# A change to a kernel

A Trainium2 kernel in raw Bass. Each change is traced through the code before it is run; then its result is given, and at the end why.

## The inputs

From the reference program:

~~~python
D_MODEL = 1024
BATCH = 1
SEQ = 256
DEPTH = 2
GRID_W = 64
CTX_LEN = 256
N_HEADS = 8
Q_LORA = 256
KV_LORA = 128
QK_NOPE = 64
QK_ROPE = 32
V_HEAD = 64
ATT_WIDTH = N_HEADS * V_HEAD
ATT_SCALE = (QK_NOPE + QK_ROPE) ** -0.5
ROPE_BASE = 10000.0
Q_BLOCK = 128
FOURIER_WIDTH = 256
POOL_WINDOWS = (2, 4, 8, 16)
POOL_GROUP = 64
POOL_WIDTH = POOL_GROUP * len(POOL_WINDOWS)
N_BRANCH = 3
IN_WIDTH = Q_LORA + KV_LORA + QK_ROPE + FOURIER_WIDTH + POOL_WIDTH + N_BRANCH * D_MODEL
SPLITS = (Q_LORA, Q_LORA + KV_LORA, Q_LORA + KV_LORA + QK_ROPE,
          Q_LORA + KV_LORA + QK_ROPE + FOURIER_WIDTH,
          Q_LORA + KV_LORA + QK_ROPE + FOURIER_WIDTH + POOL_WIDTH)
PEER_HEADS = 8
N_KEYS = 128
N_EXPERTS = N_KEYS * N_KEYS
PEER_QDIM = 256
PEER_TOPK = 16
TOKEN_BLOCK = 128
EPS = 1e-6
N_A_LAYERS = DEPTH // 2
N_B_LAYERS = DEPTH - N_A_LAYERS
D_FF = ((8 * D_MODEL // 3) + 127) // 128 * 128
CONV_WIDTH = 31
HEAD_DIM = 128
N_HEADS_2 = D_MODEL // HEAD_DIM
def setup_inputs(seed=0):
    out = dict(first_inputs(seed))
    for name, value in second_inputs(seed + 1).items():
        if name != "x":
            out[name + "_2"] = value
    return out
def setup_inputs(seed=0):
    import zlib
    import numpy as np
    out = dict(_drawn_inputs(seed))
    spreads = {}
    factors = {'norm1_g': 4.396,
     'norm2_g': 3.109,
     'b_gate': 8.0,
     'q_norm_g': 8.0,
     'kv_norm_g': 8.0,
     'pool_scale': 5.797,
     'ffn_norm_post_2': 3.587,
     'mix_norm_pre_2': 2.995,
     'mix_norm_post_2': 2.841,
     'kv_norm_2': 4.578}
    for name, (base, spread) in spreads.items():
        noise = np.random.default_rng([zlib.crc32(name.encode()), seed]).standard_normal(out[name].shape)
        drawn = base * np.exp(spread * noise) if base else spread * noise
        out[name] = __import__('jax').numpy.asarray(drawn.astype(out[name].dtype))
    for name, factor in factors.items():
        out[name] = (out[name] * factor).astype(out[name].dtype)
    return out
~~~

## The kernel

This version passes the check below. Parts that the changes do not touch are left out, as marked.

~~~python
from contextlib import ExitStack
import numpy as np
import concourse.bass as bass
from concourse import mybir
P = 128
D = 1024
KT = D // P
TOK = 256
TT = TOK // P
EPS = 1e-6
H = 8
NOPE, ROPE, VH = 64, 32, 64
# ... lines 13 to 15 left out
WA = QLORA + KVLORA + ROPE
# ... lines 17 to 22 left out
GROUPS = P // GROUP
# ... lines 24 to 33 left out
GELU_A = 0.044715
RUNS = {"c0": (1, 0), "x0": (0, 0), "x1": (0, 1), "c1": (1, 1)}
GATHERS = [(r, t) for r in ("x0", "c0", "x1") for t in range(TT)]
GATHER_NO = {g: n for n, g in enumerate(GATHERS)}
JOINED = (1, 2, 3, 5)
SUM_AT = 6
# ... lines 40 to 53 stand in the diff
RANKS = [(0, 8, 1, 9, 2, 3, 10, 4, 5, 6, 7, 11), (0, 1, 2, 3, 8, 4, 5, 6, 7, 9)]
def set_mark(t, n):
    return len(SETS[0]) * t + n + 1
def scoring(r):
    return [[("take", r)], [("pq", r, 0)], [("pq", r, 1)], [("pq", r, 2)], routes(r, 0, (0, 8))]
def begin(r, slots):
    slots[0] += [("pq", r, 3), ("pq", r, 4)] + routes(r, 0, (1,))
    slots[1] += [("pq", r, 5)] + routes(r, 0, (9,)) + [("pq", r, c) for c in (6, 7, 8)]
    ranks = routes(r, 0, RANKS[0][4:])
    for n, take in ((2, 1), (3, 1), (4, 2), (5, 2), (6, 2), (7, 1), (8, 1), (9, 1), (10, 1), (11, 1), (12, 2), (13, 1)):
        slots[n] += ranks[0:take]
        ranks = ranks[take:]
    assert not ranks
def during(r, slots):
    out = []
    for t in range(TT):
        n, mine = 0, slots[t * 2 * GROUPS:(t + 1) * 2 * GROUPS]
        while n < GROUPS:
# ... lines 72 to 75 left out
            out.append(("gather", r, t, n, m, mine[2 * n], mine[2 * n + 1]))
            n = m
        if (r, t) == ("x1", 0):
            out.append(("fb", r, t))
        out.append(("fin", r, t))
    return out
def beside_x0():
    slots = [[] for _ in range(2 * TT * GROUPS)]
    def place(n, st, step=1):
        for i, s in enumerate(st):
# ... lines 86 to 99 stand in the diff
    while at < 64:
        take = 2 if at % 2 == 0 else 1
        slots[at] += ranks[0:take]
        ranks = ranks[take:]
        at += 1
    return slots, ranks
def beside_c0(late):
    slots = [[] for _ in range(2 * TT * GROUPS)]
    def place(n, st, step=1):
        for i, s in enumerate(st):
            slots[n + i * step].extend(s if isinstance(s, list) else [s])
    place(0, late)
    at = len(late)
    for n, st in enumerate(routes("c0", 1, RANKS[1])):
# ... lines 114 to 122 stand in the diff
def beside_x1():
    slots = [[] for _ in range(2 * TT * GROUPS)]
    begin("x1", slots)
    for n, st in enumerate(routes("x1", 1, RANKS[1][0:5])):
        slots[14 + n + n // 2].append(st)
    for n, st in enumerate(routes("x1", 1, RANKS[1][5:])):
        slots[32 + n + n // 2].append(st)
    for n, st in enumerate([("final", 0), ("pre", "f0", 0), ("hT2", "f0", 0), ("fb", "x1", 1)] + [("upper",), ("lower",)] * AHEAD):
        slots[48 + 2 * n].append(st)
    return slots
def flat(pieces):
    return [st for p in pieces for st in p]
def interleave(a, b):
    out, k = [], 0
    for n, st in enumerate(a):
        out.append(st)
        while k < (n + 1) * len(b) // len(a):
            out.append(b[k])
            k += 1
    return out
def mods(l, ccs):
    return [("mod", l, cc) for cc in ccs]
# ... lines 145 to 151 stand in the diff
    mix = [fine[n] + fine[n + 1] for n in range(0, 20, 2)] + fine[20:]
    o += flat([x + y for x, y in zip(mix, m)] + scoring("x0"))
    assert len(mix) == len(m)
    slots, late = beside_x0()
    o += during("x0", slots) + during("c0", beside_c0(late))
    k = keys_stages("c1")
    o += k + flat(heads("x1") + mixing("x1") + scoring("x1"))
    return o + during("x1", beside_x1()) + [("final", 1)]
# ... lines 160 to 171 left out
BLOCKS = ["f0", "cv", "f1", "f2", "at", "f3"]
def block_stages(tag):
    return {"f": [("gu", tag), ("dn", tag)], "c": [("cin",), ("ln",), ("cout",)], "a": [("qkv",), ("moba",), ("ao",)]}[tag[0]]
def seam(tag, then):
    if not tag:
        return [("pre", then, 1), ("hT2", then, 1)]
    if not then:
        return [("post", tag, t) for t in range(TT)]
    return [("post", tag, 0), ("pre", then, 0), ("upper",), ("post", tag, 1), ("hT2", then, 0), ("pre", then, 1), ("hT2", then, 1), ("lower",)]
# ... lines 181 to 184 left out
NORMS = [("final", 0), ("pre", "f0", 0), ("final", 1)] + [st for st in ORDER2 if st[0] in ("pre", "post")]
SS2_AT = {st: 2 * n for n, st in enumerate(NORMS)}
X2_AT = {st: 2 * n for n, st in enumerate([st for st in NORMS if st[0] != "pre"])}
H2_AT, _h = {}, 0
for _st in NORMS:
    if _st[0] == "pre":
        H2_AT[_st] = _h
        _h += 4 if _st[1] == "at" else 2
def x2_before(tag, t):
    n = BLOCKS.index(tag)
    return X2_AT["post", BLOCKS[n - 1], t] if n else X2_AT["final", t]
# ... lines 196 to 210 left out
MARKS = {
    "h": (2, ["c0", "x0", "x1", "c1"]),
    "ckn": (2, ["c0", "x0", "x1", "c1"]),
    "krr": (2, ["c0", "x0", "x1", "c1"]),
    "cqn": (2, ["x0", "c0", "x1"]),
    "qr": (2, ["x0", "x1"]),
    "nmax": (16, ["x0", "c0", "x1"]),
    "pn": (16, ["x0", "c0", "x1"]),
    "mixT": (4, ["x0", "c0", "x1"]),
    "resid": (4, ["x0", "c0", "x1"]),
    "mixBC": (4, ["x1"]),
    "topd": (6, ["x0", "c0", "x1"]),
    "route": (6, ["x0", "c0", "x1"]),
    "fin": (2, ["x0", "c0", "x1"]),
    "ss": (4, ["c0", "x0", "x1", "c1"]),
    "kvss": (2, ["c0", "x0", "x1", "c1"]),
    "qss": (2, ["x0", "c0", "x1"]),
    "tope": (6, ["x0", "c0", "x1"]),
}
def mark_base(name, run):
    per, runs = MARKS[name]
    return per * runs.index(run)
def chunks_of(st):
# ... lines 234 to 240 stand in the diff
        return [("wA", (l, st[2]), 4 * WA)]
    if name == "kv":
        return [("wukv", (l,), D)] if st[2] == 2 else []
    if name == "zF":
        return [("wZ", (l, st[2]), SLOT_W)]
    if name == "four":
# ... lines 247 to 249 left out
    if name == "gate":
# ... lines 251 to 253 left out
    if name == "ybc":
        return [("wO", (l, st[2], slice(None), slice(SLOT_W // 2, SLOT_W)), SLOT_W // 2)]
    if name == "gpre":
# ... lines 257 to 266 left out
    for st in STAGES:
# ... lines 268 to 270 left out
def chunk_slots(count):
    wide, slots, last, used = first_chunks(), [], {}, {}
    for n in range(count):
        s = n % (SLOTS + ROW_SLOTS) if n < wide else min(range(SLOTS), key=lambda m: last[m])
        slots.append((s, used.get(s, 0), last.get(s)))
        last[s], used[s] = n, used.get(s, 0) + 1
    return slots
def build(nc, A, out):
# ... lines 279 to 291 left out
    with ctx:
        x = [sb("x_in", [P, TT, D]), sb("x_ctx", [P, TT, D])]
        h = [sb("h_in", [P, TT, D]), sb("h_ctx", [P, TT, D])]
        hT = sb("hT", [P, KT, TOK])
# ... lines 296 to 298 left out
        amul, junk = keysT[:, 0:D], keysT[:, D:2 * D]
        mb = sb("mb", [P, D])
        wring = sb("wring", [P, SLOTS, SLOT_W])
        rows = sb("rows", [P, GROUP, D])
        zA = [sb("zA_in", [P, TT, WA]), sb("zA_ctx", [P, TT, WA])]
# ... lines 304 to 318 left out
        ss = sb("ss", [P, 8])
# ... lines 320 to 338 left out
        at = [0]
# ... lines 340 to 346 left out
        at[0] = 2 * 1536
        sg = part(3 * 512).rearrange("p (j n) -> p j n", j=3)
        mtmp = part(512)
        at[0] = 0
        mixT = part(KT * TOK).rearrange("p (k n) -> p k n", k=KT)
        at[0] = 3072 + 2048
# ... lines 353 to 358 left out
        at[0] = 3072 + 2048
# ... lines 360 to 364 left out
        at[0] = 0
# ... lines 366 to 372 left out
        fa, fb, ia, ib = (part(P) for _ in range(4))
# ... lines 374 to 399 left out
        at[0] = 0
# ... lines 401 to 403 left out
        at[0] = 0
# ... lines 405 to 419 left out
        at[0] = KT * TOK
# ... lines 421 to 442 left out
        mark = {n: sem(n) for n in MARKS}
# ... lines 444 to 469 left out
        slots = chunk_slots(len(plan))
# ... lines 471 to 473 left out
        def at_mark(eng, name, run, n):
            eng.wait_ge(mark[name], mark_base(name, run) + n)
# ... lines 476 to 480 left out
        def release(ins, key):
            ins.then_inc(bank_free[job_bank[key]], 1)
        def taken(eng, run, banks):
            for b in banks:
                eng.wait_ge(bank_free[b], taken_at[run if run == "x1" else "x0", b])
        def norm_mark(run, k, n):
            firsts = {"c0": 0, "x0": 1, "x1": 4, "c1": 5}
            return (firsts[run] if k == 0 else {"x0": 2, "c0": 3, "x1": 6}[run]) * 2 + n
# ... lines 489 to 507 left out
        def _(pe):
# ... lines 509 to 528 left out
            def chunk():
                n = chunk_no[0]
                chunk_no[0] += 1
                s, no, _ = slots[n]
# ... lines 533 to 537 left out
            def bcast(key, run, j, half):
                s, l = RUNS[run]
                cc = 2 * j + half
                at_evac(pe, ("mod", l, cc))
# ... lines 542 to 546 left out
            def mod(l, cc):
# ... lines 548 to 557 left out
                        qd = 32 * n
                        last = pe.matmul(ps[qd:qd + 2, UPB, :], cvec[:, k, :], w[:, n * 512:(n + 1) * 512],
                                         start=(k == 0), stop=(k == KT - 1), tile_position=(0, qd))
                ended(last, ("mod", l, a, pair))
                if pair == 3:
                    for n in range(4):
# ... lines 564 to 572 stand in the diff
            def hT_(run, k):
                s = RUNS[run][0]
                hT_now[0] = (run, k)
                for a in range(2):
                    for t in range(TT):
                        if k == 2:
                            pass
                        elif t == 0:
                            pe.wait_ge(mark["h"], norm_mark(run, k, a + 1))
                        else:
                            at_evac(pe, ("bh", run, k, a))
                        b = job(("hT", run, k, t, a))
                        for j in range(4):
                            last = pe.transpose(b[:, j * P:(j + 1) * P], h[s][:, t, (4 * a + j) * P:(4 * a + j + 1) * P], ident[:, :])
                        ended(last, ("hT", run, k, t, a))
            def hT_ready():
                for t in range(TT):
                    for a in range(2):
                        at_evac(pe, ("hT", *hT_now[0], t, a))
# ... lines 592 to 603 left out
            def zA_(run, c):
                hT_ready()
                token_major([("zA", run, t) for t in range(TT)], hT, WA, c)
            def kv(run, step):
# ... lines 608 to 613 left out
                elif step == 2:
                    w = chunk()
                    at_evac(pe, ("ckT", run))
                    for t in range(TT):
                        for half in range(2):
                            key = ("kv", run, t, half)
# ... lines 620 to 631 left out
            def zF(run, c):
# ... lines 633 to 635 left out
            def four(run, step):
# ... lines 637 to 673 left out
            def q_(run, step):
# ... lines 675 to 705 left out
            def att(run, i):
# ... lines 707 to 751 left out
            def gpre(run, dp, j):
# ... lines 753 to 761 left out
            def gate(run, dp, part_):
# ... lines 763 to 784 left out
            def ybc(run, dp):
# ... lines 786 to 789 left out
            def out_(run, half, c):
# ... lines 791 to 794 left out
            def pq(run, c):
                if c == 0:
                    hT_ready()
                if c == 1:
                    pe.wait_ge(ld_keys, 16 * (["x0", "c0", "x1"].index(run) + 1))
# ... lines 800 to 866 left out
            def fb(run, t):
# ... lines 868 to 897 left out
            def hT2(tag, t):
                for gi, src in enumerate([h[1], h[0]] if tag == "at" else [h[0]]):
                    for a in range(2):
                        key = ("hT2", tag, gi, t, a)
                        b = job2(key)
                        pe.wait_ge(h2m, H2_AT["pre", tag, t] + 2 * gi + a + 1)
# ... lines 904 to 1051 left out
            def qkv():
                for name, gi in (("k2", 0), ("v2", 0), ("q2", 1)):
                    hT2_ready("at", gi)
                    src = (hkT_2, hT_2)[gi]
                    if name == "v2":
                        token_major2("at", src, "v2")
# ... lines 1058 to 1072 left out
            def moba():
                for t in range(TT):
                    for half in range(2):
                        at_evac(pe, ("v2", "at", t, half))
# ... lines 1077 to 1090 left out
                    ended(last, ("pT2", hh))
                    if hh:
                        weighted(hh - 1)
                weighted(H2 - 1)
            def ao():
                for hh in range(H2):
# ... lines 1097 to 1103 stand in the diff
                    if name in program:
                        program[name](*args)
            run_stages(ORDER + ORDER2)
            assert chunk_no[0] == len(plan) == len(chunk_done)
            assert chunk2_no[0] == len(plan_2) == len(chunk2_done)
        @block.scalar
        def _(act):
# ... lines 1111 to 1115 left out
            def copy(dst, src, key, scale=None):
                release(act.activation(dst, src, ACT.Copy) if scale is None else act.activation(dst, src, ACT.Copy, scale=scale), key)
            def squares(src, n, scratch):
                return act.activation(scratch, src, ACT.Square, accum_out=ss[:, n:n + 1])
            def start():
                act.wait_ge(ld_const, 16 * 7)
                act.activation(cth[:, :, :], cvec[:, :, :], ACT.Tanh, scale=0.5).then_inc(silu_t, 1)
            def norm(run, k):
                s = RUNS[run][0]
                if k:
                    at_mark(act, "resid", run, 4)
                elif RUNS[run][1] == 0:
                    act.wait_ge((ld_x, ld_c)[s], 16)
                else:
                    at_mark(act, "fin", ("x0", "c0")[s], 2)
                for t in range(TT):
                    squares(x[s][:, t, :], t, h[s][:, t, :]).then_inc(mark["ss"], 1)
            def hT_(run, k):
                s = RUNS[run][0]
                for a in range(2):
                    for t in range(TT):
                        key = ("hT", run, k, t, a)
                        b = at_mm(act, key)
                        copy(hT[:, 4 * a:4 * a + 4, t * P:(t + 1) * P], b.rearrange("p (j n) -> p j n", j=4), key)
            def zA_(run, c):
                if c == 0:
                    return
                s = RUNS[run][0]
                for t in range(TT):
                    key = ("zA", run, t)
                    b = at_mm(act, key)
                    copy(zA[s][:, t, :], b[:, 0:WA], key)
            def kv(run, step):
                s, l = RUNS[run]
                if step == 0:
                    for t in range(TT):
                        at_evac(act, ("zA", run, t))
                        squares(zA[s][:, t, QLORA:QLORA + KVLORA], 2 + t, ckn[:, t, :]).then_inc(mark["kvss"], 1)
# ... lines 1154 to 1173 left out
            def zF(run, c):
# ... lines 1175 to 1177 left out
            def four(run, step):
# ... lines 1179 to 1187 left out
                for pair in range(2):
                    last = act.activation(ypT[:, pair * TOK:(pair + 1) * TOK], b[:, pair * TOK:(pair + 1) * TOK], ACT.Copy,
                                          scale=vecs[:, 29 * l + 3 + pair:29 * l + 4 + pair])
                release(last, ("G", run))
            def q_(run, step):
                s, l = RUNS[run]
                if step == 0:
                    for t in range(TT):
                        squares(zA[s][:, t, 0:QLORA], 4 + t, cqn[:, t, :]).then_inc(mark["qss"], 1)
# ... lines 1197 to 1212 left out
            def att(run, i):
# ... lines 1214 to 1243 left out
            def gpre(run, dp, j):
# ... lines 1245 to 1255 left out
            def gate(run, dp, part_):
# ... lines 1257 to 1260 left out
            def out_(run, half, c):
# ... lines 1262 to 1272 left out
            def route(run, t, k, part_):
                if k >= 8 and part_ == 0:
                    hs = slice(*SETS[t][k - 8])
                    at_mark(act, "topd", run, set_mark(t, k - 8))
                    act.activation(te[:, hs, :], te[:, hs, :], ACT.Exp).then_inc(mark["tope"], 1)
            def tokens(G):
# ... lines 1279 to 1283 left out
                act.wait_ge(mark["h"], norm_mark(run, 1, 2))
                for half in range(2):
                    at_evac(act, ("bh", run, 1, half))
                for half in range(2):
                    cols = slice(half * 512, (half + 1) * 512)
                    act.activation(h_ps[:, cols], h[RUNS[run][0]][:, t, cols], ACT.Copy).then_inc(h_copied, 1)
            def take(run):
                tokens(GATHER_NO[run, 0])
            def gather(run, t, n0, n1, beside_a, beside_b):
                G = GATHER_NO[run, t]
                def diags(g):
# ... lines 1295 to 1297 left out
                    for j in range(GROUP):
                        if not (G == 0 and is_group(g, 0)):
                            act.wait_ge(upp_done, 8 * g + (P * G - GROUP + j + 1))
                        act.activation(quad_w[:, j, :], quad_id, ACT.Copy, scale=act_moved[:, j:j + 1]).then_inc(diag_ready, 1)
                def tanh(g):
                    act.wait_ge(gelu_in, g + (GROUPS * G + 1))
                    act.activation(th8[:, :], g2[:, :], ACT.Tanh, scale=GELU_C).then_inc(gelu_th, 1)
# ... lines 1305 to 1316 left out
            def fb(run, t):
# ... lines 1318 to 1328 left out
            def final(t):
# ... lines 1330 to 1335 left out
            def pre(tag, t):
# ... lines 1337 to 1340 left out
            def upper(n=1):
# ... lines 1342 to 1350 left out
            def hT2(tag, t):
# ... lines 1352 to 1355 left out
            def gu(tag):
                m0, r0, n0 = gu_base[tag]
                with act.Fori(0, TURNS) as i:
                    for j in range(TURN):
# ... lines 1360 to 1363 left out
                        act.activation(fth[:, j, :], ps[:, b, 0:TOK], ACT.Tanh, scale=0.5).then_inc(gate_th, 1)
                split_no[0] += TURN * TURNS
                for j in range(FT - TURN * TURNS):
                    upper()
                    act.activation(fth[:, j, :], at_mm(act, ("gu", tag, j))[:, 0:TOK], ACT.Tanh, scale=0.5).then_inc(gate_th, 1)
# ... lines 1369 to 1378 left out
            def cin():
                act.wait_ge(conv_h, 1)
                def weights(n0, n1):
                    for k in range(n0, n1):
# ... lines 1383 to 1387 left out
                        act.activation(diag[:, k % DIAGS, :], ident[:, :], ACT.Copy, scale=vec2[:, w:w + 1]).then_inc(tap_ready, 1)
                for c in range(8):
# ... lines 1390 to 1394 left out
                    act.activation(ctmp[:, c % 2, :], b[:, TOK:2 * TOK], ACT.Tanh, bias=vec2[:, 8 + c:9 + c], scale=0.5).then_inc(conv_th, 1)
# ... lines 1396 to 1405 left out
            def ln():
# ... lines 1407 to 1410 left out
                for c in range(8):
                    act.wait_ge(ln_d, 3 + c // 4)
                    act.activation(uth[:, c, :], uc[:, c, :], ACT.Tanh, bias=vec2[:, 280 + c:281 + c], scale=vec2[:, 272 + c:273 + c]).then_inc(ln_t, 1)
# ... lines 1414 to 1448 left out
            program = {"pre": pre, "hT2": hT2, "gu": gu, "dn": dn, "cout": cout, "ao": ao, "post": post, "cin": cin, "ln": ln, "qkv": qkv, "moba": moba,
                       "start": start, "norm": norm, "hT": hT_, "zA": zA_, "kv": kv, "zF": zF, "four": four, "q": q_, "att": att,
                       "gate": gate, "gpre": gpre, "out": out_, "pq": pq, "take": take, "route": route, "gather": gather, "fb": fb, "fin": fin, "final": final, "upper": upper}
# ... lines 1452 to 1457 left out
        def _(dve):
# ... lines 1459 to 1463 left out
            def rsqrt(dst, src, n, width):
                var, t, y = nwt[:, 0:n], nwt[:, 2:2 + n], nwi[:, 2:2 + n].bitcast(f32)
                v(dve.tensor_scalar(var, src, 1.0 / width, EPS, ALU.mult, ALU.add))
                v(dve.tensor_single_scalar(nwi[:, 0:n], var.bitcast(i32), 1, ALU.logical_shift_right))
                v(dve.tensor_scalar(nwi[:, 2:2 + n], nwi[:, 0:n], -1.0, 1597463007.0, ALU.mult, ALU.add))
                for i in range(NEWTON):
                    v(dve.scalar_tensor_tensor(t, y, -0.5, y, ALU.mult, ALU.mult))
                    v(dve.tensor_tensor(t, t, var, ALU.mult))
                    v(dve.scalar_tensor_tensor(dst if i == NEWTON - 1 else y, t, 1.5, y, ALU.add, ALU.mult))
            tails = [0]
            def tail_rsqrt(at_, t, width, factor=1.0):
                c = factor / width
                dve.wait_ge(ss2, SS2_AT[at_] + 1)
                v(dve.tensor_scalar(nwt[:, 4 + t:5 + t], ss[:, 2 * t:2 * t + 1], c, factor * EPS, ALU.mult, ALU.add))
                dve.wait_ge(ss2, SS2_AT[at_] + 2)
                dve.scalar_tensor_tensor(nwt[:, 6 + t:7 + t], ss[:, 2 * t + 1:2 * t + 2], c, nwt[:, 4 + t:5 + t], ALU.mult, ALU.add).then_inc(var_ready, 1)
                tails[0] += 1
            def first_rsqrt(at_):
                dve.wait_ge(ss2, SS2_AT[at_] + 2)
                v(dve.tensor_tensor(nwt[:, 4:5], ss[:, 0:1], ss[:, 1:2], ALU.add))
                rsqrt(ss[:, 6:7], nwt[:, 4:5], 1, D)
# ... lines 1485 to 1490 left out
            def mod(l, cc):
# ... lines 1492 to 1495 left out
                for c in range(cc - 3, cc + 1):
                    key = ("mod", l, c)
                    b = at_mm(dve, key)
                    qd, a = 32 * (c % 4), c // 4
                    m = mrows[l][qd:qd + 2, a, :]
                    ins = dve.tensor_tensor(m, m, b[qd:qd + 2, :], ALU.add)
                    if c == cc:
                        release(ins, key)
# ... lines 1504 to 1513 stand in the diff
                    cols = slice(half * 512, (half + 1) * 512)
# ... lines 1515 to 1520 stand in the diff
                    ins = dve.scalar_tensor_tensor(h[s][:, t, :], x[s][:, t, :], ss[:, 6 + t:7 + t], amul[:, :], ALU.mult, ALU.mult)
                    if t == TT - 1:
                        ins.then_inc(gain_used, 1)
                        dve.wait_ge(gain_used, gains[0])
                    else:
                        v(ins)
                for half in range(2):
                    cols = slice(half * 512, (half + 1) * 512)
                    key = ("bh", run, k, half)
                    b = at_mm(dve, key)
                    dve.tensor_tensor(h[s][:, 0, cols], h[s][:, 0, cols], b, ALU.add).then_inc(mark["h"], 1)
                    release(dve.tensor_tensor(h[s][:, 1, cols], h[s][:, 1, cols], b, ALU.add), key)
            def rotate(src, dst, t, heads, signal):
                cs = rope[:, t, 0:16].rearrange("p (r e) -> p r e", r=2).unsqueeze(1).broadcast_to([P, heads, 2, 8])
                sn = rope[:, t, 16:32].rearrange("p (r e) -> p r e", r=2).unsqueeze(1).broadcast_to([P, heads, 2, 8])
                s5 = src.rearrange("p h (r two e) -> p h r two e", r=2, two=2)
                d5 = dst.rearrange("p h (r two e) -> p h r two e", r=2, two=2)
                t4 = [rtmp[:, n, 0:heads * 16].rearrange("p (h r e) -> p h r e", h=heads, r=2) for n in range(4)]
# ... lines 1539 to 1544 left out
            def kv(run, step):
                if step:
                    return
                s = RUNS[run][0]
                at_mark(dve, "kvss", run, 2)
                rsqrt(ss[:, 6:8], ss[:, 2:4], 2, KVLORA)
                for t in range(TT):
                    dve.tensor_scalar(ckn[:, t, :], zA[s][:, t, QLORA:QLORA + KVLORA], ss[:, 6 + t:7 + t], None, ALU.mult).then_inc(mark["ckn"], 1)
                for t in range(TT):
                    kr = zA[s][:, t, QLORA + KVLORA:WA].unsqueeze(1)
# ... lines 1555 to 1557 left out
                    dve.tensor_copy(kd[:, :, NOPE:QK], kr.broadcast_to([P, H, ROPE])).then_inc(mark["krr"], 1)
            def q_(run, step):
                s = RUNS[run][0]
                if step == 0:
                    at_mark(dve, "qss", run, 2)
                    rsqrt(ss[:, 6:8], ss[:, 4:6], 2, QLORA)
                    for t in range(TT):
                        dve.tensor_scalar(cqn[:, t, :], zA[s][:, t, 0:QLORA], ss[:, 6 + t:7 + t], None, ALU.mult).then_inc(mark["cqn"], 1)
                elif step == 2 and s == 0:
                    for t in range(TT):
# ... lines 1568 to 1570 left out
                        rotate(qv, qv, t, H, lambda ins: ins.then_inc(mark["qr"], 1))
                        at_mark(dve, "qr", run, t + 1)
            def att(run, i):
# ... lines 1574 to 1576 left out
                if nk == 2:
                    b = at_mm(dve, ("s", run, i)).rearrange("p (t n) -> p t n", t=TT)
                    c = 2 * (i % 2)
                    dve.tensor_reduce(nmax[:, c:c + 2], b, axis=AX.X, op=ALU.max, negate=True).then_inc(mark["nmax"], 2)
                for t in range(TT if nk == 4 else 0):
                    key = ("s", run, i, t)
                    c = 2 * (i % 2) + t
                    dve.tensor_reduce(nmax[:, c:c + 1], at_mm(dve, key)[:, 0:nk * P], axis=AX.X, op=ALU.max, negate=True).then_inc(mark["nmax"], 1)
                for t in range(TT):
# ... lines 1586 to 1592 left out
                    dve.tensor_scalar(pp, pp, rinv[:, c:c + 1], None, ALU.mult).then_inc(mark["pn"], 1)
            def gate(run, dp, part_):
                if part_ < 3:
                    return
                if run == "x1":
# ... lines 1598 to 1600 left out
                    release(dve.scalar_tensor_tensor(m, pair_of(gate_at(run, dp, 0)), 1.0, pair_of(at_mm(dve, key)), ALU.add, ALU.mult), key)
                    at_evac(dve, key)
                    dve.tensor_tensor(m, m, pair_of(gate_at(run, dp, 1)), ALU.add).then_inc(mark["mixT"], 1)
                    return
                for j in range(3):
# ... lines 1606 to 1610 left out
                    release(dve.scalar_tensor_tensor(tmp if j else m, pair_of(gate_at(run, dp, j)), 1.0, b, ALU.add, ALU.mult), key)
# ... lines 1612 to 1614 left out
                    elif j == 2:
                        dve.tensor_tensor(m, m, tmp, ALU.add).then_inc(mark["mixT"], 1)
            def ybc(run, dp):
                kept = pair_of(gate_at(run, dp, 1))
                tmp = pair_of(zA[0].rearrange("p t n -> p (t n)")[:, 0:512])
                for j in (1, 2):
                    key = ("y", run, dp, j)
                    at_evac(dve, ("g", run, dp, j))
                    release(dve.scalar_tensor_tensor(kept if j == 1 else tmp, pair_of(gate_at(run, dp, j)), 1.0, pair_of(at_mm(dve, key)),
# ... lines 1624 to 1626 left out
                dve.tensor_tensor(kept, kept, tmp, ALU.add).then_inc(mark["mixBC"], 1)
                at_mark(dve, "mixBC", run, no)
            def out_(run, half, c):
                if c == 0:
                    return
                s = RUNS[run][0]
                cols = slice(half * 512, (half + 1) * 512)
                at_evac(dve, ("bm", run, half))
# ... lines 1635 to 1643 stand in the diff
                v(dve.match_replace(src, val[:, 0:8], src, NEG))
                v(dve.max(val[:, 8:16], src))
                v(dve.max_index(ind[:, 8:16], val[:, 8:16], src))
            def moved_rows(t, of, l, cols):
                for i in range(QUADS):
# ... lines 1649 to 1652 left out
            def route(run, t, k, part_):
                l = RUNS[run][1]
# ... lines 1655 to 1668 left out
                if part_ == 0:
# ... lines 1670 to 1674 left out
                    dve.tensor_copy(fb[:, cols], pa[:, cols]).then_inc(mark["topd"], 1)
# ... lines 1676 to 1679 left out
                for which, f, i_ in ((0, fa, ia), (1, fb, ib))[part_:part_ + 1]:
# ... lines 1681 to 1691 left out
                dve.tensor_tensor(gates[t][:, cols].rearrange("p (h k) -> p h k", k=TOP), te[:, hs, :],
                                  tsum[:, hs].unsqueeze(2).broadcast_to([P, heads_, TOP]), ALU.mult).then_inc(mark["route"], 1)
                at_mark(dve, "route", run, no)
            def gather(run, t, n0, n1, beside_a, beside_b):
                s = RUNS[run][0]
# ... lines 1697 to 1739 left out
            def weighted_sum(half):
                if half == 0:
                    return dve.tensor_tensor(mb[:, 0:512], ps[:, UPB, :], mb[:, 0:512], ALU.mult)
                for at_ in (0, 2 * QUAD):
                    here, there = slice(at_, at_ + 2 * QUAD), slice(2 * QUAD - at_, 4 * QUAD - at_)
                    ins = dve.tensor_tensor(mb[here, 512:D], ps[there, UPB + 1, :], mb[here, 512:D], ALU.mult)
# ... lines 1746 to 1753 left out
            def residual(run, t):
                s = RUNS[run][0]
                dve.wait_ge(sum_read, GATHER_NO[run, t] + 1)
                dve.tensor_tensor(x[s][:, t, :], x[s][:, t, :], mb[:, :], ALU.add).then_inc(mark["fin"], 1)
                at_mark(dve, "fin", run, t + 1)
            def fin(run, t):
# ... lines 1760 to 1763 left out
                if run == "x1" and t == TT - 1:
# ... lines 1765 to 1767 left out
                    for half in range(2):
                        cols = slice(half * 512, (half + 1) * 512)
                        v(weighted_sum(half))
                        dve.tensor_tensor(x[s][:, t, cols], x[s][:, t, cols], mb[:, cols], ALU.add).then_inc((fin_half, mark["fin"])[half], 1)
# ... lines 1772 to 1778 left out
            def final(t):
# ... lines 1780 to 1786 left out
                for half in range(2):
                    cols = slice(half * 512, (half + 1) * 512)
                    dve.scalar_tensor_tensor(x[0][:, t, cols], x[0][:, t, cols], ss[:, 6 + t:7 + t], gain[:, cols], ALU.mult, ALU.mult).then_inc(x2, 1)
            def pre(tag, t):
# ... lines 1791 to 1803 left out
                for dst, g in sets:
                    for half in range(2):
                        cols = slice(half * 512, (half + 1) * 512)
                        dve.scalar_tensor_tensor(dst[:, t, cols], x[0][:, t, cols], ss[:, 6 + t:7 + t], g[:, cols], ALU.mult, ALU.mult).then_inc(h2m, 1)
                dve.wait_ge(h2m, H2_AT["pre", tag, t] + 2 * len(sets))
# ... lines 1809 to 1811 left out
            def lower(n=1):
# ... lines 1813 to 1822 left out
            def hT2(tag, t):
# ... lines 1824 to 1874 left out
            def post(tag, t):
# ... lines 1876 to 1890 left out
                for half in range(2):
                    cols = slice(half * 512, (half + 1) * 512)
                    dve.scalar_tensor_tensor(x[0][:, t, cols], h[1][:, t, cols], ss[:, 6 + t:7 + t], x[0][:, t, cols], ALU.mult, ALU.add).then_inc(x2, 1)
            def cin():
                dve.wait_ge(ld_vec2, 16 * 2)
                v(dve.memset(upad[:, :, 0:PAD], 0.0))
                dve.memset(ones, 1.0 / D).then_inc(ones_set, 1)
# ... lines 1898 to 1900 left out
                def tap(c, j):
                    w = vec2[:, 16 + j * 8 + c:17 + j * 8 + c]
                    if j:
                        dve.wait_ge(dve_step, at_[c])
                        ins = dve.scalar_tensor_tensor(uc[:, c, :], upad[:, c, j:j + TOK], w, uc[:, c, :], ALU.mult, ALU.add)
# ... lines 1906 to 1953 left out
            def biased(hh):
# ... lines 1955 to 1960 left out
                for t in range(TT):
                    own[0] += 1
                    at_.append(own[0])
# ... lines 1964 to 1970 left out
            def moba():
                def lower_out(hh):
                    key = ("pv2", hh)
                    dve.wait_ge(att2_hi, hh + 1)
                    release(dve.tensor_tensor(attT_2[1][:, hh, :], at_mm(dve, key)[:, 0:TOK], attT_2[0][:, hh, :].bitcast(f32), ALU.subtract), key)
                for hh in range(H2):
# ... lines 1977 to 1979 left out
                    for t in range(TT):
# ... lines 1981 to 1983 left out
                        at_.append(own[0])
# ... lines 1985 to 1987 left out
                        dve.wait_ge(dve_step, at_[t])
                        pp = p2[:, hh % 4, t, :]
                        dve.tensor_scalar(pp, pp, rinv[:, c:c + 1], None, ALU.mult).then_inc(p2_ready, 1)
                    if hh >= 2:
                        lower_out(hh - 2)
# ... lines 1993 to 1999 stand in the diff
                    if name in program:
                        program[name](*args)
            run_stages(ORDER + ORDER2)
        @block.sync
        def _(sp):
# ... lines 2005 to 2010 left out
            def chunks(k):
                for _ in range(k):
                    c = n[0]
                    n[0] += 1
                    s, _, before = slots[c]
# ... lines 2016 to 2019 left out
            def load_gain(vec):
# ... lines 2021 to 2023 left out
                sp.dma_start(gain[:, :], vec.unsqueeze(0).broadcast_to([P, D])).then_inc(ld_gain, 16)
            def per_stage(name, *args):
                if name in ("kv", "q"):
                    return int(args[1] == 2)
                return {"mod": 2, "zA": 1, "zF": 1, "four": 2 - args[-1] if name == "four" else 0, "gate": 1, "gpre": 1, "ybc": 1, "out": 1}.get(name, int(name == "pq" and args[1] < 8))
# ... lines 2029 to 2035 stand in the diff
                        load_gain(A["final_g"])
                elif name == "pq" and args[1] == 0:
                    prev = {"x0": None, "c0": "x0", "x1": "c0"}[args[0]]
                    if prev:
                        sp.wait_ge(mm_done, mm_at["sc", prev, 7])
                    chunks(1)
                    sp.wait_ge(gain_used, gains[0])
                    sp.dma_start(keysT[:, :], A["keysT"][RUNS[args[0]][1]]).then_inc(ld_keys, 16)
                else:
                    chunks(per_stage(name, *args))
                if name == "mod" and args == [0, 3]:
                    sp.dma_start(x[0][:, :, :], A["x"].rearrange("(t p) d -> p t d", p=P)).then_inc(ld_x, 16)
            n2, stage_at = [0], 0
            def slot2_free(c):
                if c >= SLOTS2:
                    sp.wait_ge(mm_done, chunk2_done[c - SLOTS2])
                elif c < SLOTS:
                    last = max(m for m in range(len(plan)) if slots[m][0] == c)
# ... lines 2054 to 2063 left out
            def pre_gain(n):
                if n < len(BLOCKS):
                    tag = BLOCKS[n]
                    sp.wait_ge(pre_used, n) if n > 1 else sp.wait_ge(x2, X2_AT["final", 1] + 2)
                    src = A["ffn_pre"][int(tag[1])] if tag[0] == "f" else A["mix_pre"][0] if tag == "cv" else A["kv_norm"]
                    sp.dma_start(gain[:, :], src.unsqueeze(0).broadcast_to([P, D])).then_inc(pre_in, 16)
                    if tag == "at":
                        sp.dma_start(second_gain, A["mix_pre"][1].unsqueeze(0).broadcast_to([P, D])).then_inc(second_in, 16)
            def post_gain(n):
# ... lines 2073 to 2078 left out
                sp.dma_start(mb[:, :], src.unsqueeze(0).broadcast_to([P, D])).then_inc(post_in, 16)
            chunks2_to(SLOTS)
            sp.wait_ge(mm_done, mm_at["hT", "c1", 0, 1, 1])
            sp.dma_start(first_gain, A["ffn_pre"][0].unsqueeze(0).broadcast_to([P, D])).then_inc(first_in, 16)
# ... lines 2083 to 2123 left out
        def _(pool):
            copies = [0]
            def gather(run, t):
                G = GATHER_NO[run, t]
                if G == 0:
                    pool.wait_ge(mm_done, max(chunk_done[n] for n in range(len(plan)) if slots[n][0] >= SLOTS))
# ... lines 2130 to 2195 left out
            for n, norm in enumerate(NORMS[2:]):
                t = norm[-1]
                pool.wait_ge(var_ready, n + 1)
                pool.tensor_tensor(ss[:, 6 + t:7 + t], nwt[:, 6 + t:7 + t], minus_half[:, 0:1], ALU.pow).then_inc(rs_ready, 1)
# ... lines 2200 to 2216 left out
    half = ROPE // 2
# ... lines 2218 to 2232 left out
    cols = lambda v: v.reshape(-1, P).T
# ... lines 2234 to 2285 left out
~~~

## The check

Each version is built for the chip and then run in the instruction-level simulator with its race detector on. The run must end, and the outputs must be finite and agree with the reference within bounds. A version can fail by a data race, a semaphore race, a deadlock, NaN or inf, wrong values, a read of memory that it has not written, or a refusal by the build. The simulator fills memory that was never written with NaN and refuses most reads of bytes that still belong to an earlier tile.

## Change 1, to the kernel above

~~~diff
--- before.py
+++ after.py
@@ -40,14 +40,14 @@
 QUAD = 32
 QUADS = P // QUAD
 def keys_stages(r):
-    return [("norm", r, 0), ("hT", r, 0), ("zA", r, 0), ("zA", r, 1)] + [("kv", r, k) for k in range(4)]
+    return [("scale", r, 0), ("norm", r, 0), ("hT", r, 0), ("zA", r, 0), ("zA", r, 1)] + [("kv", r, k) for k in range(4)]
 def branches(r):
     return [[("zF", r, 0)], [("zF", r, 1)], [("four", r, 0), ("q", r, 0)], [("four", r, 1), ("q", r, 1)], [("q", r, 2)], [("q", r, 3)]]
 def heads(r):
     return [[("att", r, i)] for i in range(H + 2)]
 def mixing(r):
     gates_ = [[("gate", r, dp, part)] for dp in range(4) for part in (range(4) if r != "x1" else (3,))]
-    return gates_ + [[("out", r, half, c)] for half in range(2) for c in range(2)] + [[("norm", r, 1)], [("hT", r, 1)]]
+    return gates_ + [[("out", r, half, c)] for half in range(2) for c in range(2)] + [[("scale", r, 1), ("norm", r, 1)], [("hT", r, 1)]]
 def routes(r, t, ks):
     return [("route", r, t, k, part) for k in ks for part in range(2)]
 SETS = [[(0, 1), (1, 2), (2, 4), (4, 8)], [(0, 4), (4, 8)]]
@@ -86,14 +86,15 @@
             slots[n + i * step].extend(s if isinstance(s, list) else [s])
     begin("x0", slots)
     for n, st in enumerate(routes("x0", 1, RANKS[1])):
-        slots[14 + n // 2].append(st)
+        slots[14 + n // 2 + (n > 5) - (n > 18)].append(st)
     slots[2].append(("hT", "c0", 2))
     early = [("gpre", "c0", dp, j) for dp in range(4) for j in range(3)]
     place(2, early[0:9], 2)
-    place(26, branches("c0"))
-    place(32, heads("c0"))
+    slots[24].append(("scale", "c0", 1))
+    place(25, branches("c0"))
+    place(31, heads("c0"))
     place(32, early[9:], 2)
-    place(42, [("gate", "c0", dp, 3) for dp in range(4)] + [("out", "c0", half, c) for half in range(2) for c in range(2)])
+    place(41, [("gate", "c0", dp, 3) for dp in range(4)] + [("out", "c0", half, c) for half in range(2) for c in range(2)])
     place(50, [("norm", "c0", 1), ("hT", "c0", 1)] + [("pq", "c0", c) for c in range(9)])
     ranks = routes("c0", 0, RANKS[0])
     at = 55
@@ -114,9 +115,11 @@
         slots[at + n - (n + 1) // 5].append(st)
     at += 16
     k = keys_stages("x1")
-    place(3, k[0:4] + [("gpre", "x1", dp, j) for dp in range(3) for j in (1, 2)], 2)
+    slots[2].append(k[0])
+    slots[4].append(k[1])
+    place(5, k[2:5] + [("gpre", "x1", dp, j) for dp in range(3) for j in (1, 2)], 2)
     assert at < 30
-    place(at, [k[4:6]] + k[6:])
+    place(at, [k[5:7]] + k[7:])
     place(32, branches("x1") + [("gpre", "x1", dp, 0) for dp in range(3)], 2)
     place(50, [("ybc", "x1", 0), ("ybc", "x1", 1), ("gpre", "x1", 3, 1), ("gpre", "x1", 3, 2), ("ybc", "x1", 3), ("ybc", "x1", 2), ("gpre", "x1", 3, 0)], 2)
     return slots
@@ -145,7 +148,7 @@
 def order():
     o = [("start",)] + mods(0, range(4))
     x = branches("x0")
-    units = [[st] for st in keys_stages("c0") + keys_stages("x0")] + [x[0] + x[1], x[2] + x[3]] + x[4:] + heads("x0")
+    units = [[st] if st[0] != "norm" else [("scale", *st[1:]), st] for r in ("c0", "x0") for st in keys_stages(r)[1:]] + [x[0] + x[1], x[2] + x[3]] + x[4:] + heads("x0")
     o += flat(interleave(units, [[st] for st in mods(0, range(4, 12))]))
     m = [[st] for st in mods(1, range(12))]
     fine = mixing("x0")
@@ -234,7 +237,7 @@
     name = st[0]
     if name == "mod":
         return [("wmod", (st[1], 2 * st[2] + n), SLOT_W) for n in range(2)]
-    if name in ("start", "final", "pre", "hT2", "fb", "upper", "lower"):
+    if name in ("start", "final", "pre", "hT2", "fb", "upper", "lower", "scale"):
         return []
     l = RUNS[st[1]][1]
     if name == "zA":
@@ -564,9 +567,10 @@
                         key = ("mod", l, 4 * a + n)
                         mm_at[key], job_bank[key], job_use[key] = count[0], UPB, uses[UPB]
                 chunk_end(2)
-            def norm(run, k):
+            def scale(run, k):
                 for half in range(2):
                     bcast(("bs", run, k, half), run, 1 + 3 * k, half)
+            def norm(run, k):
                 for half in range(2):
                     bcast(("bh", run, k, half), run, 3 * k, half)
             hT_now = [None]
@@ -1097,7 +1101,7 @@
                     at_evac(pe, ("pv2", hh))
                 by_tile("at", attT_2)()
             program = {"hT2": hT2, "gu": gu, "dn": dn, "cin": cin, "ln": ln, "cout": cout, "qkv": qkv, "moba": moba, "ao": ao,
-                       "start": start, "mod": mod, "norm": norm, "hT": hT_, "zA": zA_, "kv": kv, "zF": zF, "four": four, "q": q_, "att": att,
+                       "start": start, "mod": mod, "scale": scale, "norm": norm, "hT": hT_, "zA": zA_, "kv": kv, "zF": zF, "four": four, "q": q_, "att": att,
                        "gate": gate, "gpre": gpre, "ybc": ybc, "out": out_, "pq": pq, "take": take, "gather": gather, "fb": fb, "fin": fin}
             def run_stages(stages):
                 for name, *args in stages:
@@ -1504,10 +1508,7 @@
                     else:
                         v(ins)
             gains = [0]
-            def norm(run, k):
-                s = RUNS[run][0]
-                dve.wait_ge(mark["ss"], norm_mark(run, k, 2))
-                rsqrt(ss[:, 6:8], ss[:, 0:2], 2, D)
+            def scale(run, k):
                 gains[0] += 1
                 dve.wait_ge(ld_gain, 16 * gains[0])
                 for half in range(2):
@@ -1515,6 +1516,10 @@
                     key = ("bs", run, k, half)
                     b = at_mm(dve, key)
                     release(dve.scalar_tensor_tensor(amul[:, cols], b, 1.0, gain[:, cols], ALU.add, ALU.mult), key)
+            def norm(run, k):
+                s = RUNS[run][0]
+                dve.wait_ge(mark["ss"], norm_mark(run, k, 2))
+                rsqrt(ss[:, 6:8], ss[:, 0:2], 2, D)
                 for half in range(2):
                     at_evac(dve, ("bs", run, k, half))
                 for t in range(TT):
@@ -1635,9 +1640,9 @@
                 for t in range(TT):
                     key = ("o", run, half, t)
                     b = at_mm(dve, key)
-                    release(dve.tensor_tensor(amul[:, t * 512:(t + 1) * 512], b, mb[:, cols], ALU.mult), key)
+                    release(dve.tensor_tensor(junk[:, t * 512:(t + 1) * 512], b, mb[:, cols], ALU.mult), key)
                     at_evac(dve, key)
-                    dve.tensor_tensor(x[s][:, t, cols], x[s][:, t, cols], amul[:, t * 512:(t + 1) * 512], ALU.add).then_inc(mark["resid"], 1)
+                    dve.tensor_tensor(x[s][:, t, cols], x[s][:, t, cols], junk[:, t * 512:(t + 1) * 512], ALU.add).then_inc(mark["resid"], 1)
             def top16(val, ind, src):
                 v(dve.max(val[:, 0:8], src))
                 dve.max_index(ind[:, 0:8], val[:, 0:8], src)
@@ -1993,7 +1998,7 @@
                 lower_out(H2 - 2)
                 lower_out(H2 - 1)
             program = {"pre": pre, "hT2": hT2, "gu": gu, "dn": dn, "cout": cout, "qkv": qkv, "ao": ao, "post": post, "cin": cin, "ln": ln, "moba": moba,
-                       "start": start, "mod": mod, "norm": norm, "kv": kv, "q": q_, "att": att, "gate": gate, "ybc": ybc, "out": out_, "route": route,
+                       "start": start, "mod": mod, "scale": scale, "norm": norm, "kv": kv, "q": q_, "att": att, "gate": gate, "ybc": ybc, "out": out_, "route": route,
                        "gather": gather, "fin": fin, "final": final, "lower": lower}
             def run_stages(stages):
                 for name, *args in stages:
@@ -2029,7 +2034,7 @@
             for name, *args in STAGES:
                 if name == "mod" and args == [1, 0]:
                     sp.dma_start(mrows[1][:, :, :], A["bmod"][1]).then_inc(ld_mrow, 16)
-                if name == "norm":
+                if name == "scale":
                     load_gain(A["norm2_g" if args[1] else "norm1_g"][RUNS[args[0]][1]])
                 elif name == "final":
                     if args[0] == 0:
~~~

### Trace

1. The hunks in order.
- `keys_stages` and `mixing`: a new stage `scale` goes in front of `norm`.
- `beside_x0`: the x0, t=1 route stages get new slots; `("scale","c0",1)` goes to slot 24; branches, heads and gate/out of c0 move one slot earlier.
- `beside_c0`: scale x1 in slot 2, norm x1 in slot 4, the rest re-indexed.
- `order`: the scale/norm pair becomes one unit.
- `chunks_of`: scale has no weights.
- PE: the `bs` broadcasts move to `scale`; the program table is extended.
- DVE: the `amul` computation and `gains` move to `scale`; rsqrt stays in `norm`; `out_` scratch moves from `amul` to `junk`; the table is extended.
- SP: `load_gain` is triggered by `scale`.

2. `order`. `keys_stages(r)[1:]` drops the leading scale, and each `norm` becomes `[("scale", *st[1:]), st]`. For c0 that gives ("scale","c0",0), ("norm","c0",0). The number of units is unchanged, so `interleave` spreads the mods as before. `o += k` for c1 runs scale, norm, hT and so on. Closed.

3. `beside_c0`. Now k = [scale, norm, hT, zA0, zA1, kv0..kv3]. `k[2:5]` lands at 5, 7, 9 and gpre starts at 11, as before. `[k[5:7]] + k[7:]` is kv0+kv1, kv2, kv3, which matches the old `[k[4:6]] + k[6:]`. Norm in slot 4 precedes hT in slot 5. Closed.

4. Can two scales run before one norm, so that `amul` or the single `gain` buffer is overwritten? Scale c0,1 is at slot 24 of x0 and its norm at slot 50, with no other scale between. Scale x1,0 is at slot 2 of the c0 phase, norm at 4. Elsewhere the two are adjacent. `gains[0]` at `dve.wait_ge(gain_used, gains[0])` is therefore that of the same pair. Closed by the slot numbers.

5. Is `amul` (`keysT[:, 0:D]`) disturbed between slots 24 and 50? The keys of c0 load at `("pq","c0",0)`, slot 52, after `sp.wait_ge(gain_used, gains[0])`, which norm satisfies. The x0 keys are read by PE in the pq stages, the last in slot 1; scale waits `at_mm(dve, ("bs","c0",1,half))`, a later matmul. The Trainium skill, on the TensorE page, says matmuls start and complete in program order, so the key reads are over. `out_` now runs inside that window, at slots 45 to 48, and this is why its scratch had to leave `amul`.

6. Is `junk` safe in `out_`? It is `keysT[:, D:2 * D]`, written after `at_mm(dve, key)` for ("o",...), later on PE than the key reads, and read after `at_evac(dve, key)`. The next keys DMA waits for `gain_used`, incremented by norm after `resid` 4 has passed through ACT's squares into `mark["ss"]`. Other users of `junk` are in omitted lines and cannot be checked. The printed users close.

7. PE and DVE take both stages in the same list order. bs is allocated by `job`-style keys in `scale` and released by DVE in `scale`; bh likewise in `norm`. The broadcast source needs `at_evac(pe, ("mod", l, cc))`, and layer 0 modulation precedes the gather phases. SP's `load_gain` at slot 24 needs only earlier norms. No cycle shows here.

8. The new slot formula: `slots[14 + n // 2 + (n > 5) - (n > 18)].append(st)`. `routes("x0", 1, RANKS[1])` lists k in (0,1,2,3,8,4,5,6,7,9), each with part 0 then part 1, so n = 0..19.
- n=0,1: slot 14. n=4,5: slot 16.
- n=6,7: 14+3+1 = 18. Slot 17 gets no route.
- n=10,11: 14+5+1 = 20.
- n=16,17: 14+8+1 = 23.
- n=18: 14+9+1-0 = 24.
- n=19: 14+9+1-1 = 23.
So n=19, which is `("route","x0",1,9,1)`, lands in slot 23 and n=18, which is `("route","x0",1,9,0)`, lands in slot 24.

9. Could the emission order restore part 0 before part 1? `during` passes `mine[2 * n]` and `mine[2 * n + 1]` as `beside_a` and `beside_b`. Slot 23 is the second slot of group 11 and slot 24 the first of group 12, in a later gather stage or a later group. Slot 23 is thus traced first: k=7 parts 0 and 1, then k=9 part 1; then slot 24: k=9 part 0, then scale. The order is reversed. In the old formula both were in slot 23, part 0 first.

10. What part 1 needs from part 0. For k=9, `SETS[1][1]` = (4, 8). Part 0 on DVE copies `fb[:, cols]` with `.then_inc(mark["topd"], 1)`. On ACT, `if k >= 8 and part_ == 0` waits `at_mark(act, "topd", run, set_mark(t, k - 8))`, with set_mark(1,1) = 4+1+1 = 6, then runs Exp over `te[:, 4:8, :]` and increments `tope` to 6. Part 1 on DVE ends with `dve.tensor_tensor(gates[t][:, cols]..., te[:, hs, :], tsum[:, hs]...)`, which reads the exponentiated `te`, an ACT result.

11. Which wait guards that read? `tope` has per-run count 6, one per set, and its only printed increment is ACT's Exp. A cross-engine read of `te` needs a DVE wait on it; the line itself is in the omitted 1681 to 1691 or 1676 to 1679. If it stands ahead of the weights in part 1, DVE waits for tope 6 while topd stands at 5 (four sets for t=0 and k=8 for t=1). The sixth topd increment is in part 0, behind that wait on the same in-order queue. ACT cannot pass `topd` 6, so `tope` stays at 5. That is a cycle.

12. If the wait sat only in part 0, part 1 would form gates for heads 4 to 7, token tile 1, from `te` and `fb` of another set, and the outputs would be wrong. The printed structure, with Exp launched in part 0 and `te` consumed in part 1, speaks for the wait being in part 1.

13. The other route placements keep order: k=8 is n=8,9 in slot 19, after heads 0 to 3 in slots 14 to 18. k=4..7 fill 20 to 23. Only the last pair is reversed.

14. The scale/norm split and the `junk` move hold on the printed lines. The reversed parts of `("route","x0",1,9,·)` are certain on every schedule. DVE is forecast to block on the sixth `tope` for x0, with ACT blocked on the sixth `topd`; wrong gates are the fallback if the omitted wait lies elsewhere.

Verdict before the run: it deadlocks (chance of passing: 4 in 100).

### Result

The version deadlocked.

~~~text
DeadlockException: Deadlock detected!
simulate(): machine quiescent with 11 timeline(s) still parked — deadlock:
  Core 0: DVE waits for ACT, ACT waits for DVE.
  The program has branches, so an instruction said to be still to come may never run.
  Core 0: DVE is stuck at I-16597 (TensorReduce, kernel.py:1695): tope (Sem125) is 5 and must be >= 6. ACT I-11807 (Activation, kernel.py:1281) would add 1, but ACT is stuck at it; 12 more instructions would add to it.
  Core 0: ACT is stuck at I-11807 (Activation, kernel.py:1281): topd (Sem119) is 5 and must be >= 6. DVE I-16633 (TensorCopy, kernel.py:1680) would add 1, but comes 27 instructions after I-16597, where DVE is stuck; 12 more instructions would add to it.
  Core 0: SP is stuck at I-23387 (DMACopy, kernel.py:2024): mm_done (Sem100) is 192 and must be >= 193. PE I-2141 (Matmult, kernel.py:601) would add 1, but comes 34 instructions after I-2096, where PE is stuck; 511 more instructions would add to it.
  Core 0: PL is stuck at I-30755 (FusedRegOps,
~~~

## Trying a fix

Steps 8 to 11 found it: DVE parks for `tope` 6 in part 1 of `("route","x0",1,9,·)`, ahead of the `topd` copy that ACT awaits. The message is cut at PL. Lowering the bound to 17 puts both parts in slot 23, leaving slot 24 to `scale`.

~~~diff
--- before.py
+++ after.py
@@ -87,5 +87,5 @@
     begin("x0", slots)
     for n, st in enumerate(routes("x0", 1, RANKS[1])):
-        slots[14 + n // 2 + (n > 5) - (n > 18)].append(st)
+        slots[14 + n // 2 + (n > 5) - (n > 17)].append(st)
     slots[2].append(("hT", "c0", 2))
     early = [("gpre", "c0", dp, j) for dp in range(4) for j in range(3)]
~~~

With the bound at 17, n=18 and n=19 both reach slot 23, after k=7 and in append order, so part 0 raises `topd` to 6 before DVE waits for `tope` 6. The routes still end before tile 1 begins at slot 32. The remaining risk is a fault the deadlock hid: left-out users of `junk`, or branches moved to slot 25 over shared scratch. The printed orders support a pass. Chance of passing: 84 in 100.

The patched version passed the check.

The pass confirms that both parts of k=9 in slot 23, part 0 first, end the circular wait. It is a cure: only the reversed pair's order is restored, with no wait added, and the `scale` split and the `junk` scratch stay. Slot 23 now holds four route stages. The moved branches and `junk` passed together with the rest, so neither is proven alone; the patched version was not run on a chip.

## Why change 1 failed

The rule comes from the code and the message: two in-order queues stand still when each waits for an increment queued behind the other's wait. The Trainium skill, on the TensorE page, calls the ScalarE and VectorE queues strict FIFO, so a chip would hang too.

Before the change, `slots[14 + n // 2]` gave both parts of every rank one slot, in append order. No wait protected that order; the shared slot did.

The trace in hindsight. Steps 8 to 11 decided it, and their slots and counts hold. Step 11 rested on a left-out line for the place of the `tope` wait. The message settles it: the wait comes ahead of part 0's copy, so step 12's alternative of wrong gates falls away. Step 6 left other users of `junk` open, and step 7 relied on a `load_gain` body only partly printed. The patched version keeps the scale/norm split and the `junk` scratch, and the check raised nothing against either.

To carry over. When a slot formula for paired stages gains a correction term, compute the slot of every index, above all for any pair that a threshold can split, and confirm that each part 0 still precedes its part 1. Then follow the cross-engine waits of any reversed pair.
